# A change to a kernel

A Trainium2 kernel in raw Bass. Each change is traced through the code before it is run; then its result is given, and at the end why.

## The inputs

From the reference program:

~~~python
D_MODEL = 2048
BATCH = 1
SEQ = 256
DEPTH = 2
CTX_LEN = 256
GRID_W = 64
D_MIX = D_MODEL
HEAD_DIM = 128
ATTN_W = D_MIX // 2
N_HEADS = ATTN_W // HEAD_DIM
N_KV_HEADS = 2
GQA_GROUP = N_HEADS // N_KV_HEADS
KV_W = N_KV_HEADS * HEAD_DIM
POOL_W = D_MIX // 4
POOL_WINDOWS = (2, 4, 8, 16)
POOL_GROUPS = len(POOL_WINDOWS)
POOL_GC = POOL_W // POOL_GROUPS
FOURIER_W = D_MIX - ATTN_W - POOL_W
FOURIER_GROUPS = 4
FOURIER_GC = FOURIER_W // FOURIER_GROUPS
OFF_Q = 0
OFF_K = OFF_Q + ATTN_W
OFF_V = OFF_K + KV_W
OFF_POOL = OFF_V + KV_W
OFF_FOURIER = OFF_POOL + POOL_W
OFF_GATE = OFF_FOURIER + FOURIER_W
IN_W = OFF_GATE + D_MIX
Q_BLOCK = 128
ROPE_THETA = 10000.0
AXIS_ROT = HEAD_DIM // 2
EPS = 1e-6
CHUNK = 64
N_EVEN = (DEPTH + 1) // 2
N_ODD = DEPTH // 2
ROPE_THETA_2 = 500000.0
NORM_EPS = 1e-5
A_HEADS = 8
A_HEAD_DIM = 128
A_ROPE_DIM = A_HEAD_DIM // 4
A_NOPE_DIM = A_HEAD_DIM - A_ROPE_DIM
A_V_DIM = 128
A_WIDTH = A_HEADS * A_V_DIM
A_Q_RANK = 512
A_KV_RANK = 256
def setup_inputs(seed=0):
    out = dict(first_inputs(seed))
    for name, value in second_inputs(seed + 1).items():
        if name != "x":
            out[name + "_2"] = value
    return out
def setup_inputs(seed=0):
    import zlib
    import numpy as np
    out = dict(_drawn_inputs(seed))
    spreads = {}
    factors = {'ctx': 2.764,
     'ada_b': 3.637,
     'norm_g': 4.535,
     'q_norm_g': 8.0,
     'k_norm_g': 8.0,
     'pool_scale': 6.022,
     'norm_xattn_2': 8.0,
     'norm_mem_2': 8.0,
     'final_norm_2': 8.079,
     'dsa_cq_norm_2': 3.866,
     'dsa_ckv_norm_2': 8.0,
     'dsa_kidx_norm_2': 3.577,
     'rwkv_w2_2': 3.572,
     'rwkv_a0_2': 3.548,
     'rwkv_k_k_2': 8.0,
     'rwkv_k_a_2': 6.28,
     'rwkv_ln_w_2': 6.966,
     'rwkv_ln_b_2': 7.308,
     's5_lam_re_2': 64.0,
     's5_lam_im_2': 22.056,
     's5_log_dt_2': 25.08,
     's5_b_re_2': 30.808,
     's5_b_im_2': 31.312,
     's5_c_re_2': 30.896,
     's5_c_im_2': 30.944,
     's5_b_glu_2': 39.678,
     'norm_ffn_2': 4.637}
    for name, (base, spread) in spreads.items():
        noise = np.random.default_rng([zlib.crc32(name.encode()), seed]).standard_normal(out[name].shape)
        drawn = base * np.exp(spread * noise) if base else spread * noise
        out[name] = jnp.asarray(drawn.astype(out[name].dtype))
    for name, factor in factors.items():
        out[name] = (out[name] * factor).astype(out[name].dtype)
    return out
~~~

## The kernel

This version passes the check below. Parts that the changes do not touch are left out, as marked.

~~~python
import numpy as np
import concourse.bass as bass
from concourse import mybir
from contextlib import ExitStack
F = mybir.dt.float32
FR = mybir.dt.float32r
I32 = mybir.dt.int32
ACT = mybir.ActivationFunctionType
ALU = mybir.AluOpType
AX = mybir.AxisListType
P = 128
RING = 3
# ... lines 13 to 17 left out
        self.sem, self.n, self.at = sem, 0, {}
    def up(self, key=None, by=1):
        self.n += by
        if key is not None:
            self.at[key] = self.n
        return self.sem, by
    def of(self, key):
        return self.sem, self.at.get(key, 1)
# ... lines 26 to 29 left out
        self.do, self.met = do, {}
    def wait_ge(self, sem, value):
        if value > self.met.get(sem.name, 0):
            self.met[sem.name] = value
            self.do.wait_ge(sem, value)
# ... lines 35 to 40 left out
class Banks:
    def __init__(self, banks):
        self.banks, self.i, self.free = banks, 0, [None] * len(banks)
    def take(self, sig, key):
        j = self.i % len(self.banks)
        self.i += 1
        was, self.free[j] = self.free[j], (sig, key)
        return self.banks[j], (was[0].of(was[1]) if was else (sig.sem, 0))
    def part(self, a, b):
        p = Banks(self.banks[a:b])
        p.free = self.free[a:b]
        return p
# ... lines 53 to 58 left out
def r3(ap, k):
    return ap.rearrange("p (k t) -> p k t", k=k)
class K:
    def __init__(self, nc, ctx, D, at, cat):
# ... lines 63 to 66 left out
        self.act, self.dve, self.gps = sem("act_result"), sem("dve_result"), sem("pool_result")
# ... lines 68 to 73 left out
        self.ps = [ctx.enter_context(nc.psum_tensor(f"ps{i}", [P, 512], F)) for i in range(8)]
# ... lines 75 to 92 left out
        self.sq = [self.scr[:, 1024:2048], self.scr[:, 3072:4096]]
# ... lines 94 to 96 left out
        self.at, self.cat = at, cat
# ... lines 98 to 111 left out
        self.bank = {}
# ... lines 113 to 116 left out
        self.slabs, self.piece, self.raw, self.first, self.out_by = [], [], {}, {}, []
# ... lines 118 to 225 left out
def act_feed(K, to):
    a = K.a
    while K.fed["a"] < to:
# ... lines 229 to 235 left out
        for h in range(kt // n):
            s = slice(h * n, h * n + n)
            a.do.activation(K.parts_of(p)[0][:, s, :], w[:, s, :], ACT.Copy).then_inc(*K.hi.up((p, h)))
def dve_feed(K, to):
    v = K.v
    while K.fed["v"] < to:
# ... lines 242 to 250 left out
        v.do.tensor_tensor(lo[:, s, :], w[:, s, :], hi[:, s, :].bitcast(F), ALU.subtract).then_inc(*K.lo.up(p))
def pool_feed(K, to):
    g = K.g
    while K.fed["g"] < to:
# ... lines 255 to 265 left out
        g.do.tensor_tensor(lo[:, s, :], w[:, s, :], hi[:, s, :].bitcast(F), ALU.subtract).then_inc(*K.lo2.up(p))
def ahead(K, p):
    return p if p in K.stop or p + 1 == len(K.piece) else p + 1
def pe_tile(K, p, op, opkey, freed, side=None, every=4, order=None):
# ... lines 270 to 316 left out
def act_part(K, op, opkey, k, src):
    K.a.do.activation(part(op, 0, k, src), src, ACT.Copy).then_inc(*K.act.up((*opkey, k)))
def dve_part(K, op, opkey, k, src):
    K.v.wait_ge(*K.act.of((*opkey, k)))
    K.v.do.tensor_tensor(part(op, 1, k, src), src, part(op, 0, k, src).bitcast(F), ALU.subtract).then_inc(*K.dve.up((*opkey, k)))
def pe_norm(K, key, kt):
    pe = K.pe
    b, was = K.xb.take(K.act, (*key, "std"))
    K.bank[key] = b
    pe.wait_ge(*was)
    for k in range(kt):
        pe.wait_ge(*(K.dve if k % 2 else K.act).of((*key, "sq", k)))
        t = pe.do.matmul(b[:, 0:256], K.ones, K.sq[k // 4 % 2][:, k % 4 * 256:k % 4 * 256 + 256], start=k == 0, stop=k == kt - 1)
        if k % 4 == 3 or k == kt - 1:
            t.then_inc(*K.prod.up((*key, "sq", k // 4)))
def act_norm_sum(K, key, src, kt, D, eps):
    a = K.a
    for k in range(0, kt, 2):
        if k >= 8:
            a.wait_ge(*K.prod.of((*key, "sq", k // 4 - 2)))
        a.do.activation(K.sq[k // 4 % 2][:, k % 4 * 256:k % 4 * 256 + 256], src(k), ACT.Square).then_inc(*K.act.up((*key, "sq", k)))
    a.wait_ge(*K.prod.of((*key, "sq", (kt - 1) // 4)))
    a.do.activation(K.rstd, K.bank[key][:, 0:256], ACT.Sqrt, bias=K.eps[eps], scale=1.0 / D).then_inc(*K.act.up((*key, "std")))
def dve_norm_sum(K, key, src, kt):
    v = K.v
    for k in range(1, kt, 2):
        if k >= 8:
            v.wait_ge(*K.prod.of((*key, "sq", k // 4 - 2)))
        v.do.tensor_tensor(K.sq[k // 4 % 2][:, k % 4 * 256:k % 4 * 256 + 256], src(k), src(k), ALU.mult).then_inc(*K.dve.up((*key, "sq", k)))
# ... lines 346 to 362 left out
def dve_shifted(K, op, opkey, k, y, shift):
    K.v.wait_ge(*K.act.of((*opkey, k)))
    K.v.do.scalar_tensor_tensor(out=half(op, 1, k), in0=y, scalar=shift(k), in1=half(op, 0, k).bitcast(F), op0=ALU.add,
                                op1=ALU.subtract).then_inc(*K.dve.up((*opkey, k)))
# ... lines 367 to 370 left out
        v.do.scalar_tensor_tensor(out=dst(k), in0=src(k), scalar=gain(k), in1=K.rstd, op0=ALU.mult,
                                  op1=ALU.mult).then_inc(*K.dve.up((*key, "y", k)))
def adder(K, key):
    return K.gps if key in (("nf", 0), ("nf", 1)) else K.dve
def act_square(K, key, k, src, z=0, gain=1.0):
# ... lines 376 to 378 left out
    a.do.activation(K.sqr[z][k % 2] if k else K.acc[z], src, ACT.Square, scale=gain).then_inc(*K.act.up((*key, "sq", k)))
def dve_square(K, key, k, z=0):
    v = K.v
    if k:
        v.wait_ge(*K.act.of((*key, "sq", k)))
# ... lines 384 to 386 left out
def pool_square(K, key, k):
    g = K.g
    g.wait_ge(*K.act.of((*key, "sq", k)))
    if k > 1:
        g.wait_ge(*K.gps.of((*key, "acc", k - 1)))
    g.do.tensor_tensor(K.acc[0], K.acc[0], K.sqr[0][k % 2], ALU.add).then_inc(*K.gps.up((*key, "acc", k)))
def pe_total(K, key, z=0):
    pe = K.pe
    b, was = K.xb.take(K.act, (*key, "std"))
    K.bank[key] = b
# ... lines 397 to 410 left out
    K.a.do.activation(half(op, 0, k), src, ACT.Identity, scale=gain).then_inc(*K.act.up((*opkey, k)))
def dve_scaled(K, op, opkey, k, src, gain):
    K.v.wait_ge(*K.act.of((*opkey, k)))
    K.v.do.scalar_tensor_tensor(out=half(op, 1, k), in0=src, scalar=gain, in1=half(op, 0, k).bitcast(F), op0=ALU.mult,
                                op1=ALU.subtract).then_inc(*K.dve.up((*opkey, k)))
# ... lines 416 to 445 left out
def act_turn(K, h, n, qt):
# ... lines 447 to 450 left out
    a.do.activation(h.pt(n)[:, 0:j, qt * P:(qt + 1) * P], r3(K.bank[h.key("pt", n, qt)][:, 0:h.nk], j),
                    ACT.Copy).then_inc(*K.act.up(h.key("ptc", n, qt)))
# ... lines 453 to 463 left out
def dve_max(K, h, n, qt, mask=None):
# ... lines 465 to 478 left out
def act_exp(K, h, n, qt, masked=False):
# ... lines 480 to 487 left out
    a.do.activation(h.p(n, qt), x, ACT.Exp, bias=st[:, 1:2], scale=SC, accum_out=st[:, 2:3]).then_inc(*K.act.up(h.key("ex", n, qt)))
# ... lines 489 to 498 left out
    K.X = r3(K.place("x1", K.low, 8192), 16)
    K.M = r3(K.place("m", o, 4096), 16)
    K.cst = K.place("const1", o + 4096, 1920)
    o += 4096 + 1920
    con = lambda n: K.cst[:, K.cat[n][0]:K.cat[n][0] + K.cat[n][1]]
    K.cos1, K.sin1, K.perm1, K.csc = con("cos1"), con("sin1"), con("perm1"), con("csc")
    K.cn, K.snneg = r3(con("cn"), 2), r3(con("snneg"), 2)
    ada = K.place("ada", o + 4736, 304)
    K.ada = [ada[:, 96 * i:96 * i + 96].rearrange("p (k s) -> p k s", s=2) for i in range(2)]
    K.sil = ada[:, 0:16]
    K.gsc = ada[:, 192:224].rearrange("p (k s) -> p k s", s=2)
    K.sc, K.sel = ada[:, 224:286], ada[:, 288:290]
    K.fgn = K.sil
    K.KT = r3(K.place("kt", o, 1024), 2)
    K.VT = K.place("vt", o + 1024, 1024).rearrange("p (t d) -> p t d", t=4)
    z = K.place("z", o + 2048, 1920)
    K.qb = [z[:, 256 * i:256 * i + 256] for i in range(3)]
    K.zb = [z[:, 640 * i:640 * i + 640] for i in range(3)]
    K.fw = K.place("fw", o + 3968, 512)
    K.r2 = K.place("r2", o + 4480, 256)
    scr = K.scr
    K.tq = scr[:, 0:256]
    K.tsq = [scr[:, 256:512], scr[:, 512:768]]
    K.row = scr[:, 768:1024]
    K.fb = [scr[:, 1024 + 256 * i:1280 + 256 * i] for i in range(4)]
    K.sg = [scr[:, 3072:3328], scr[:, 3328:3584]]
    K.ub = [scr[:, 2048 + 512 * i:2560 + 512 * i] for i in range(4)]
    K.vb = [scr[:, 1024:1280], scr[:, 1280:1536]]
# ... lines 527 to 570 left out
    K.bank[key] = b
# ... lines 572 to 592 left out
        K.turning = None
# ... lines 594 to 597 left out
        K.turning = K.fills[K.fill[p]]
def before(l, c):
    return (l, c - 1) if c else (0, 23) if l else None
def act_row(K, l, c):
# ... lines 602 to 605 left out
    a.do.activation(K.row, K.bank["ada", l, c][:, 0:256], ACT.Copy).then_inc(*K.act.up(("row", l, c)))
# ... lines 607 to 633 left out
def act_norm1_parts(K, l, s):
# ... lines 635 to 639 left out
    for k in range(16):
        a.wait_ge(*K.dve.of(("n1", l, s, "y", k)))
        a.do.activation(half(K.opa, 0, k), K.M[:, k, :], ACT.Identity, bias=sh(k)).then_inc(*K.act.up(("h", l, s, k)))
# ... lines 643 to 657 left out
        v.do.scalar_tensor_tensor(out=K.M[:, k, :], in0=x_at(K, s)(k), scalar=K.gsc[:, k, s:s + 1], in1=K.rstd, op0=ALU.mult,
                                  op1=ALU.mult).then_inc(*K.dve.up(("n1", l, s, "y", k)))
# ... lines 660 to 779 left out
def act_gates(K, l, s):
    a, p = K.a, K.first["gate", l, s]
    act_feed(K, p)
    for n in range(16):
# ... lines 784 to 787 left out
        a.do.activation(K.sg[n % 2], K.M[:, n, :], ACT.Sigmoid).then_inc(*K.act.up(("gate", l, s, n)))
# ... lines 789 to 800 left out
def act_small(K, what, l, s, n):
# ... lines 802 to 806 left out
    a.do.activation(u[:, 0:w], K.bank[(what + "1", *t)][:, 0:w], ACT.Copy).then_inc(*K.act.up((what + "1", *t)))
# ... lines 808 to 812 left out
    a.do.activation(K.fb[2 + n % 2], K.bank[(what + "2", *t)][:, 0:256], ACT.Copy).then_inc(*K.act.up((what + "2", *t)))
def dve_gates(K, l, s):
    v, p = K.v, K.first["gate", l, s]
    dve_feed(K, p)
    for n in range(16):
        dve_feed(K, ahead(K, p + n))
        dve_sum(K, p + n, K.M[:, n, :]).then_inc(*K.dve.up(("gsum", l, s, n)))
        v.wait_ge(*K.act.of(("gate", l, s, n)))
        v.do.tensor_tensor(K.M[:, n, :], K.M[:, n, :], K.sg[n % 2], ALU.mult).then_inc(*K.dve.up(("gate", l, s, n)))
# ... lines 822 to 837 left out
def dve_small(K, what, l, s, n):
# ... lines 839 to 842 left out
    if what == "pool":
        v.do.scalar_tensor_tensor(out=m, in0=b, scalar=K.col(f"ps{l}", n), in1=m, op0=ALU.mult, op1=ALU.mult).then_inc(*K.dve.up(("pool3", *t)))
# ... lines 845 to 877 left out
    v.do.scalar_tensor_tensor(out=buf, in0=buf, scalar=gain, in1=K.r2, op0=ALU.mult, op1=ALU.mult).then_inc(*K.dve.up(("hnorm", *t, n)))
def dve_rotate(K, t, n, buf):
# ... lines 880 to 885 left out
    v.do.tensor_tensor(buf, buf, K.tq, ALU.add).then_inc(*K.dve.up(("rot", *t, n)))
# ... lines 887 to 940 left out
def act_vturn(K, l, s, n):
    K.a.wait_ge(*K.prod.of(("vv", l, s, n)))
    K.a.do.activation(K.VT[:, 2 * s:2 * s + 2, P * n:P * n + P], r3(K.bank["vv", l, s, n][:, 0:256], 2),
                      ACT.Copy).then_inc(*K.act.up(("vv", l, s, n)))
# ... lines 945 to 996 left out
def pe_heads(K, l, s, h, i):
# ... lines 998 to 1008 left out
    if 0 <= i - 3 < 8:
        n = i - 3
        for qt in range(2):
# ... lines 1012 to 1014 left out
            pe.wait_ge(*K.dve.of((("hnorm" if s else "rot"), *t, n)))
# ... lines 1016 to 1049 left out
def dve_queries(K, l, s):
    v, t, h = K.v, ("q", l, s), heads1(K, l, s)
    for i in range(13):
# ... lines 1053 to 1060 left out
        if 0 <= i - 5 < 8:
            n = i - 5
            v.wait_ge(*K.prod.of(h.key("pv", n)))
            v.do.tensor_tensor(K.M[:, n, :], K.bank[h.key("pv", n)][:, 0:256], K.M[:, n, :], ALU.mult).then_inc(*K.dve.up(h.key("out", n)))
# ... lines 1065 to 1092 left out
def act_wout(K, l, s):
# ... lines 1094 to 1096 left out
    else:
        a.wait_ge(*K.dve.of(("att", l, s, "out", 7)))
        a.do.activation(K.sqr[0][0], K.M[:, 0, :], ACT.Copy).then_inc(*K.act.up("mix0"))
        for k in range(15, -1, -1):
# ... lines 1101 to 1104 left out
            act_part(K, K.opb, ("mix", l, s), k, K.M[:, k, :] if k else K.sqr[0][0])
# ... lines 1106 to 1110 left out
def dve_wout(K, l, s):
    v, p = K.v, K.first["wout", l, s]
    v.wait_ge(*K.dve.of(("att", l, s, "out", 7)))
    if l == 0:
        dve_part(K, K.opa, ("mix", l, s), 7, K.M[:, 7, :])
    else:
        for k in range(15, -1, -1):
            dve_part(K, K.opb, ("mix", l, s), k, K.M[:, k, :] if k else K.sqr[0][0])
# ... lines 1119 to 1121 left out
    elif l:
# ... lines 1123 to 1142 left out
        K.turning = (0, c)
# ... lines 1144 to 1193 left out
def places2(K):
    K.x = r3(K.place("x2", K.low, 4096), 16)
    K.mixw = K.place("mix", K.low + 4096, 4096)
    K.mix = r3(K.mixw, 16)
    o = K.rest
    K.opb = K.place("opb", o, 8192, FR)
    ev = K.place("even", o, 8960)
    K.R, K.KK, K.VV = (r3(ev[:, 2048 * i:2048 * i + 2048], 8) for i in range(3))
    K.LO = r3(ev[:, 6144:6912], 3)
    K.cq, K.ckv, K.kid, K.kro = r3(ev[:, 6912:7936], 4), r3(ev[:, 7936:8448], 2), ev[:, 8448:8704], ev[:, 8704:8960]
    K.spare = ev[:, 6912:8960]
    K.rr, K.omu = K.scr[:, 3072:3328], K.scr[:, 3328:3355]
    K.ht = [K.scr[:, 0:256], K.scr[:, 256:512]]
    q = 12288
    d = K.place("dsa", q + 8192, 7168)
    K.wk = d[:, 0:1024]
    K.ckvT = r3(d[:, 3072:3584], 2)
    K.q8, K.qi = r3(d[:, 1024:3072], 8), r3(d[:, 3584:5632], 8)
    K.SC, K.NEG = r3(d[:, 5632:6144], 2), r3(d[:, 6144:6656], 2)
    K.rot = [d[:, 6656 + 256 * i:6912 + 256 * i] for i in range(2)]
    dc, e = K.mixw[:, 2048:2820], K.scr
    K.dc, K.tab = dc, K.mixw[:, 2820:3844].rearrange("p (a b t) -> p a b t", a=2, b=2)
    K.permA, K.permI, K.inv, K.allow = dc[:, 0:P], dc[:, P:256], dc[:, 256:260], r3(dc[:, 260:772], 2)
    K.an, K.turns, K.iota = (e[:, 512 + 256 * i:768 + 256 * i] for i in range(3))
    K.sqd, K.rsd = [e[:, 1280 + 256 * i:1536 + 256 * i] for i in range(4)], [e[:, 2304 + 256 * i:2560 + 256 * i] for i in range(3)]
    K.sfi, K.wix = e[:, 3360:3362], r3(e[:, 3392:3424], 2)
    w = K.place("rwkv", q, 16384)
    i0 = K.piece[K.first["mixout", 0]][4]
    K.lent = {i0: ("kkn", 3), i0 + 1: ("oc", 3), i0 + 2: ("oc", 3)}
    lora, ra, rb = (K.ring[:, i % RING, :] for i in K.lent)
    eight = lambda a, k: r3(a[:, 512 * k:512 * k + 512], 8)
    K.lwA, K.aaA, K.kkA = ([eight(w, 4 * a + n) for n in range(4)] for a in range(3))
    K.by_chunk = [w[:, 2048 * a:2048 * a + 2048].rearrange("p (n i t) -> p i n t", n=4, i=8) for a in range(3)]
    K.L, K.Wi = w[:, 6144:6656], eight(w[:, 6656:7168], 0)
    K.Wp = w[:, 7168:7688].rearrange("p (i t) -> p i t", i=8)
    u = w[:, 8192:16384]
    K.LW = r3(lora[:, 0:3072], 3)
    K.A, K.RW = ([eight(u[:, a:a + 1024], d) for a in (7168, 0, 1024)] for d in range(2))
    K.BR, K.KA, K.KR = ([eight(u[:, a:a + 1536], d) for a in (2048, 5632)] for d in range(3))
    K.gg = [eight(u, 7 + n) for n in range(4)]
    K.gg_by = u[:, 3584:5632].rearrange("p (n i t) -> p i n t", n=4, i=8)
    K.VTc, K.BTc, K.KTc = ([eight(ra, 2 * a + d) for d in range(2)] for a in range(3))
    K.cmask = ra[:, 3584:4096]
    K.S, K.Ss, K.Rb, K.Ub = [eight(rb, d) for d in range(2)], eight(rb, 2), eight(rb, 3), eight(rb, 4)
    K.Pd, K.Qd, K.X0, K.X1, K.Tt, K.Px, K.oc, K.osq = (eight(K.scr, d) for d in range(8))
    K.rkb, K.T = ([eight(K.spare, 2 * d + a) for d in range(2)] for a in range(2))
    K.kksq = r3(w[:, 6144:8192], 8)
    K.rc = rc = K.place("rwkc", o + 8960, 1920)
    m = lambda d: rc[:, 64 * d:64 * d + 64]
    K.mU, K.mUi, K.u16, K.l16, K.l32, K.l64, K.i64 = (m(d) for d in range(7))
    K.b64, K.ind, K.spread = rc[:, 448:576], rc[:, 576:832].rearrange("p (i h) -> p i h", i=8), rc[0:32, 832:1856]
# ... lines 1245 to 1257 left out
    u5 = K.place("s5u", o, 11056)
    K.U = r3(u5[:, 0:4096], 16)
    K.row5 = [u5[:, 8192 + 1024 * i:9216 + 1024 * i] for i in range(2)]
    K.BT5 = K.row5
    e = u5[:, 10240:11056]
    K.ph5, K.r45, K.lre5, K.lim5, K.fr5, K.fi5 = (e[:, 64 * i:64 * i + 64] for i in range(6))
    K.half5, K.io5 = [e[:, 384:386], e[:, 386:388]], e[:, 456:712]
    f = K.place("s5", q, 16384)
    rot = lambda a, x, n, w: [a[:, x + w * i:x + w * i + w] for i in range(n)]
    z = (K.first["odin"] + 14) % 2 * 4096
    K.TC, K.TB = [K.mixw, f[:, 4096 - z:8192 - z]], [u5[:, 4096:8192], f[:, z:z + 4096]]
    K.an5 = rot(u5, 8192, 2, 512)
    K.K5, K.aq, K.at5 = K.scr[:, 0:1536], K.scr[:, 1536:2048], K.scr[:, 2048:2560]
    K.sq5, K.wv5 = rot(K.scr, 2560, 2, 256), rot(K.scr, 3072, 2, 512)
# ... lines 1272 to 1279 stand in the diff
def pe_evin(K):
    for n in range(35):
        side = None if n else pe_totals(K, ("nf",), ("nm", 0))
        pe_tile(K, K.first["evin"] + n, K.opa, ("nm", 0, "h"), (K.dve, ("evs", n)), side, 6)
        pe_dsa_ahead(K, n)
def shifted(K, n):
    m = 32 if n == 34 else P
    d = (K.R, K.KK, K.VV)[n // 8 - 1][:, n % 8, :] if n < 32 else K.LO[0:m, n - 32, :]
# ... lines 1288 to 1358 left out
def pe_dsa_ahead(K, n):
    pe = K.pe
    if n in (9, 11, 13):
# ... lines 1362 to 1366 left out
        pe.wait_ge(*K.act.of((key, "sq")))
# ... lines 1368 to 1387 left out
def act_dsa_ahead(K, n):
# ... lines 1389 to 1394 left out
    if n in (8, 10, 12):
        key, src, _, _ = dsa_norms(K)[(n - 8) // 2]
        a.wait_ge(*K.dve.of(("evn", {8: 3, 10: 5, 12: 6}[n])))
        for k, x in enumerate(src):
            a.do.activation(K.sqd[k], x, ACT.Square).then_inc(*K.act.up((key, "sq")))
    if n == 20:
        a.wait_ge(*K.load["dsac"].of("dsac"))
        a.wait_ge(*K.prod.of("wix"))
        a.do.activation(K.wix, r3(K.bank["wix"][:, 0:256], 2)[:, :, 32:48], ACT.Copy, scale=1.0 / 32).then_inc(*K.act.up("wix"))
        a.do.activation(K.kro, K.kro, ACT.Copy, scale=K.inv[:, 2:3]).then_inc(*K.act.up("kro"))
    if n in (23, 28):
        i = (n - 23) // 5
        a.wait_ge(*K.dve.of(("angle", i)))
        a.do.activation(dsa_tables(K)[2 * i + 1], K.an, ACT.Sin).then_inc(*K.act.up())
        a.do.activation(K.turns, K.an, ACT.Sin, scale=0.5).then_inc(*K.act.up(("sine", i)))
def dve_dsa_ahead(K, n):
    v, an, y, tab = K.v, K.an, K.turns, dsa_tables(K)
# ... lines 1412 to 1427 left out
    for i in range(2):
        m = n - 19 - 5 * i
        if m == 0:
            v.wait_ge(*K.dve.now())
            v.do.tensor_scalar(an, K.iota, K.sfi[:, 1:2], K.inv[:, i:i + 1], ALU.add, ALU.mult).then_inc(*K.dve.up())
            v.wait_ge(*K.dve.now())
            v.do.tensor_scalar(y, an, float(1 / (2 * np.pi)), MAG, ALU.mult, ALU.add).then_inc(*K.dve.up())
# ... lines 1435 to 1437 left out
        if m in (1, 2):
            for cc in ((C1,), (C2, C3))[m - 1]:
                v.wait_ge(*K.dve.now())
                v.do.scalar_tensor_tensor(out=an, in0=y, scalar=-cc, in1=an, op0=ALU.mult, op1=ALU.add).then_inc(*K.dve.up())
        if m == 3:
            v.wait_ge(*K.dve.now())
            v.do.tensor_scalar(an, an, 3.1415925, -3.1415925, ALU.min, ALU.max).then_inc(*K.dve.up(("angle", i)))
# ... lines 1445 to 1450 left out
    if n in (32, 33):
# ... lines 1452 to 1454 left out
        v.do.tensor_tensor(an, K.bank[key][:, 0:256], sin, ALU.mult).then_inc(*K.dve.up((*key, "sin")))
        v.do.tensor_tensor(buf, buf, cos, ALU.mult).then_inc(*K.dve.up())
        v.wait_ge(*K.dve.now())
        v.do.tensor_tensor(buf, buf, an, ALU.add).then_inc(*K.dve.up((*key, "done")))
def rotated(K):
    return K.rot
# ... lines 1461 to 1599 left out
def act_dsa(K):
# ... lines 1601 to 1603 left out
    a.do.activation(K.ckvT.rearrange("p a b -> p (a b)"), K.bank["ckvT"][:, 0:512], ACT.Copy).then_inc(*K.act.up("ckvT"))
    for n in range(11):
        if n < 8:
            a.wait_ge(*K.prod.of(done_of("qidx", n)))
            a.do.activation(K.qi[:, n, :], K.bank["qidx", n][:, 0:256], ACT.Copy).then_inc(*K.act.up(("qidx", n)))
# ... lines 1609 to 1618 left out
    for n in range(8):
        a.wait_ge(*K.prod.of(done_of("uq", n)))
        a.do.activation(K.q8[:, n, :], K.bank["uq", n][:, 0:256], ACT.Copy).then_inc(*K.act.up(("uq", n)))
# ... lines 1622 to 1624 left out
    for i in range(13):
        if i < 8:
# ... lines 1627 to 1631 left out
            a.do.activation(ql(K, i), K.bank["lat", i][:, 0:512], ACT.Copy).then_inc(*K.act.up(("lat", i)))
# ... lines 1633 to 1638 left out
        if 0 <= i - 3 < 8:
# ... lines 1640 to 1643 left out
            a.do.activation(olat(K, n), K.bank[h.key("pv", n)][:, 0:512], ACT.Copy).then_inc(*K.act.up(("ol", n)))
# ... lines 1645 to 1681 left out
def dve_select(K):
    v = K.v
    def of(qt):
        return K.SC[:, qt, :], K.m8[:, qt, :], *(K.scr[:, 1536 + 1024 * qt + 256 * i:1792 + 1024 * qt + 256 * i] for i in range(4))
    def at(key, qt):
# ... lines 1687 to 1751 left out
def pe_bank(K, banks, key, freed):
    b, was = banks.take(*freed)
    K.bank[key] = b
    K.pe.wait_ge(*was)
    return b
# ... lines 1757 to 1774 left out
def pe_columns(K):
# ... lines 1776 to 1778 left out
    for j in range(4):
        bs = [pe_bank(K, K.wide, ("p" + name, j), (K.act, (name, 2 * j + 1))) for name in ("lw", "aa")]
# ... lines 1781 to 1823 left out
def act_columns(K):
# ... lines 1825 to 1831 left out
    for j in range(4):
        a.wait_ge(*K.prod.of(("pgg", j)))
        for i in range(2):
            a.do.activation(K.gg_by[:, 2 * j + i, :, :], r3(K.bank["pgg", j][:, 256 * i:256 * i + 256], 4),
                            ACT.Copy).then_inc(*K.act.up(("gg", j)))
# ... lines 1837 to 1861 left out
def act_prepare(K, n):
# ... lines 1863 to 1880 left out
    for i in range(8):
        a.do.activation(K.rkb[n % 2][:, i, :], chunk_of(K.R, n)[:, i, :], ACT.Copy, scale=K.col("r_k", i)).then_inc(*K.act.up(("Rr", n)))
# ... lines 1883 to 1929 left out
def act_turned(K, n):
    a = K.a
    for name, dst in (("VT", K.VTc), (None, None), ("BT", K.BTc), ("KT", K.KTc)):
        yield
        if name:
            a.wait_ge(*K.prod.of(("p" + name, n)))
            a.do.activation(dst[n % 2], bank8(K, ("p" + name, n)), ACT.Copy).then_inc(*K.act.up((name, n)))
# ... lines 1937 to 2005 left out
def act_inverse(K, n):
# ... lines 2007 to 2010 left out
    a.do.activation(K.Pd, bank8(K, ("P2", n)), ACT.Copy).then_inc(*K.act.up(("Pd", n, 1)))
    a.do.activation(K.Qd, bank8(K, ("Q2", n)), ACT.Copy).then_inc(*K.act.up(("Qd", n, 1)))
    yield
    a.wait_ge(*K.prod.of(("P4", n)))
    a.do.activation(K.Qd, bank8(K, ("Q4", n)), ACT.Copy).then_inc(*K.act.up(("Qd", n, 2)))
    a.do.activation(K.Pd, bank8(K, ("P4", n)), ACT.Copy).then_inc(*K.act.up(("Pd", n, 2)))
    yield
    a.wait_ge(*K.prod.of(("P4T", n)))
    a.do.activation(K.Qd, bank8(K, ("Q8", n)), ACT.Copy).then_inc(*K.act.up(("Qd", n, 3)))
    yield
    yield
    for j in range(2):
        a.wait_ge(*K.prod.of(("pTt", n, j)))
        a.do.activation(K.Tt, bank8(K, ("pTt", n, j)), ACT.Copy).then_inc(*K.act.up(("Tt", n, j)))
        a.wait_ge(*K.prod.of(("pPx", n, j)))
        a.do.activation(K.Px, bank8(K, ("pPx", n, j)), ACT.Copy).then_inc(*K.act.up(("Px", n, j)))
# ... lines 2027 to 2060 left out
def pe_chunk(K, n):
# ... lines 2062 to 2087 left out
    pe_by_head_onto(K, K.bank["po", n], K.BR[d], K.Ub, last=True).then_inc(*K.prod.up(("po", n)))
    yield
def act_chunk(K, n):
    a = K.a
    for name, dst in (("Rb", K.Rb), ("Ub", K.Ub)):
        a.wait_ge(*K.prod.of(("p" + name, n)))
        a.do.activation(dst, bank8(K, ("p" + name, n)), ACT.Copy).then_inc(*K.act.up((name, n)))
# ... lines 2095 to 2127 left out
def dve_finish(K, n):
# ... lines 2129 to 2134 left out
    v.do.tensor_tensor(oc, bank8(K, ("po", n)), along(K.omean), ALU.subtract).then_inc(*K.dve.up(("oc", n)))
# ... lines 2136 to 2333 left out
def act_xvturn(K, l, n):
    K.a.wait_ge(*K.prod.of(("xv", l, n)))
    K.a.do.activation(K.VX[:, :, P * n:P * n + P], r3(K.bank["xv", l, n][:, 0:256], 2), ACT.Copy).then_inc(*K.act.up(("xv", l, n)))
# ... lines 2337 to 2472 left out
def act_s5_columns(K):
# ... lines 2474 to 2487 left out
    a.do.activation(K.lamT, K.bank["lamT"][0:64, 0:256], ACT.Copy).then_inc(*K.act.up("lamT"))
def dve_s5_columns(K):
# ... lines 2490 to 2549 left out
    tt(fi, fi, x, ALU.subtract)
    tt(fi, fi, ph2, ALU.mult, "fi")
def dve_s5_table(K, j):
# ... lines 2553 to 2560 left out
    if which == "c":
        over = lambda a: a[:, :, None].broadcast_to([P, 64, 16])
        a, b = (over(K.lre5), over(K.lim5)) if j else (over(K.fr5), over(K.fi5))
# ... lines 2564 to 2574 left out
    for c in range(2):
        v.do.tensor_tensor(dst[c], src[c], a, ALU.mult).then_inc(*K.dve.up())
        yield
        for h in range(2):
            s = slice(g // 2 * h, g // 2 * h + g // 2)
# ... lines 2580 to 2582 left out
            v.do.tensor_tensor(dst[c][:, s], dst[c][:, s], T, ALU.add if c else ALU.subtract).then_inc(*K.dve.up(("table", j)))
            yield
def act_s5_pads(K, j):
# ... lines 2586 to 2589 left out
    for u in range(4 * j, 4 * j + 4):
# ... lines 2591 to 2594 left out
        for q in range(2):
# ... lines 2596 to 2601 left out
            a.do.activation(o, i, ACT.Copy, scale=K.half5[which == "b"][:, q:q + 1]).then_inc(*K.act.up(("pad", u)))
# ... lines 2603 to 2619 left out
def pool_s5_rows_back(K):
# ... lines 2621 to 2623 left out
    for c in range(2):
        for r in range(4):
            for q in range(2):
                at = 32 * r + 16 * q
                rows = K.D["s5lam"].rearrange("(m r) (c q t) -> r c q m t", r=4, c=2, q=2)[r, c, q]
                g.do.dma_start(K.row5[c][at:at + 16, :].rearrange("p (m t) -> p m t", m=16),
                               rows[None].broadcast_to([16, 16, 64])).then_inc(*K.load["row5"].up("row5", 16))
# ... lines 2631 to 2682 left out
def pool_odin(K):
    g, p = K.g, K.first["odin"]
# ... lines 2685 to 2700 left out
    for rt in K.rt5:
        g.do.memset(r3(rt, 4)[:, :, 0:1], 0.0).then_inc(*K.gps.up("zeros"))
    pool_s5_angle(K, 1)
    pool_feed(K, p + 15)
def sp_s5_tables(K):
    sp, p = K.sp, K.first["odin"]
# ... lines 2707 to 2711 left out
    sp.wait_ge(*K.prod.of(("z5", 3)))
    load_b(K, sp, 2)
    sp.wait_ge(*K.prod.of(("y5", 3)))
    load_c(K, sp, 2)
    sp.wait_ge(*K.prod.of(("z5", 7)))
    load_b(K, sp, 3)
    sp.wait_ge(*K.prod.of(("y5", 7)))
    load_c(K, sp, 3)
ORDER_K = {0: 2, 3: 3, 6: 1, 9: 0}
def pe_odin(K):
    for n in range(16):
        side = None if n else pe_totals(K, ("nm", 1))
        pe_tile(K, K.first["odin"] + n, K.opa, ("nm", 1, "h"), (K.dve, ("us", n)), side, 6)
# ... lines 2725 to 2733 stand in the diff
    pe = K.pe
    b, was = K.xb.take(K.act, ("K", s))
    K.bank["K", s] = b
    pe.wait_ge(*was)
    pe.wait_ge(*K.load["kc"].of(("kc", s)))
    pe.wait_ge(*K.act.of(("bt", s)))
    C = K.TC[0].rearrange("p (k j c i) -> p k j c i", k=4, j=16, c=2)
    B = K.BT5[s % 2].rearrange("p (c j i) -> p c j i", c=2, j=16)
    for m in range(4):
# ... lines 2743 to 2747 left out
def act_odin(K):
    a, p = K.a, K.first["odin"]
    for n in range(16):
# ... lines 2751 to 2753 left out
        if n in ORDER_K:
            s = ORDER_K[n]
            a.wait_ge(*K.load["bt%d" % (s % 2)].of(("bt", s)))
            a.do.activation(K.BT5[s % 2][:, 512:1024], K.BT5[s % 2][:, 512:1024], ACT.Copy, scale=-1.0).then_inc(*K.act.up(("bt", s)))
        if n - 1 in ORDER_K:
            s = ORDER_K[n - 1]
            a.wait_ge(*K.prod.of(("K", s)))
            a.do.activation(K.K5[:, 384 * s:384 * s + 384], K.bank["K", s][:, 0:384], ACT.Copy).then_inc(*K.act.up(("K", s)))
# ... lines 2762 to 2765 left out
def dve_odin(K):
    v, p, steps = K.v, K.first["odin"], dve_s5(K)
# ... lines 2768 to 2778 left out
def pool_s5_angle(K, m):
# ... lines 2780 to 2783 left out
    else:
        g.wait_ge(*K.gps.of(("angle5", m - 1)))
    four = in_fours(K.io5)[:, :, 0][:, None, None, :].broadcast_to([P, 2, 4, 64])
    turn = of_step(K.ph5, 2 * m, 2)[:, :, :, None].broadcast_to([P, 2, 4, 64])
    g.do.tensor_tensor(K.aq.rearrange("p (d m k) -> p d m k", d=2, m=4), four, turn, ALU.mult).then_inc(*K.gps.up(("turn5", m)))
    g.wait_ge(*K.act.of(("whole5", m)))
    g.do.tensor_scalar(K.at5, K.at5, -MAG, None, ALU.add).then_inc(*K.gps.up())
    g.wait_ge(*K.gps.now())
    if m >= 2:
        g.wait_ge(*K.act.of(("tab", 2 * m - 3)))
    g.do.tensor_tensor(K.an5[m % 2], K.aq, K.at5, ALU.subtract).then_inc(*K.gps.up(("angle5", m)))
def act_s5_whole(K, m):
# ... lines 2796 to 2808 stand in the diff
    a.do.activation(sq, sq, ACT.Square).then_inc(*K.act.up())
    if n >= 3:
        a.wait_ge(*K.dve.of(("w", n - 3)))
    a.do.activation(r3(rt, 4)[:, :, 1:64], of_step(K.r45, n)[:, 0, :, None].broadcast_to([P, 4, 63]), ACT.Copy).then_inc(*K.act.up())
    a.wait_ge(*K.act.now())
# ... lines 2814 to 2820 stand in the diff
        pe_s5_out(K, s, 0)
        if s < 2:
            pe_s5_in(K, s + 2)
        pe_s5_out(K, s, 1)
def pe_s5_in(K, s):
# ... lines 2826 to 2832 stand in the diff
            for c in range(2):
                for q in range(4):
                    q0 = 32 * q
                    t = pe.do.matmul(bs[q][:, 256 * c + 64 * m:256 * c + 64 * m + 64], B[q0:q0 + 32, 3 - r, m, c, :],
                                     K.U[q0:q0 + 32, 4 * s + m, 64 * r:64 * r + 64], start=r + m + c == 0, stop=r + m + c == 7)
# ... lines 2838 to 2844 stand in the diff
    pe.wait_ge(*K.dve.of(("x", 4 * s + 3)))
    pe.wait_ge(*K.gps.of(("x", 4 * s + 3)))
    C = K.TC[s % 2].rearrange("p (k j c i) -> p k j c i", k=4, j=16, c=2)
    direct = K.K5.rearrange("p (m k i) -> p m k i", m=16, k=3)
    for m in (2 * h, 2 * h + 1):
        y = b[:, 256 * (m % 2):256 * (m % 2) + 256]
        for z in range(2):
            for q in range(4):
                pe.do.matmul(y[32 * q:32 * q + 32, 192:256], C[:, 0, 4 * m + q, z, :],
                             K.p5[4 * s % 8 + q][:, 512 * z + 64 * m:512 * z + 64 * m + 64], start=z == 0, stop=z == 1)
# ... lines 2855 to 2859 left out
        for r in range(3):
            for z in range(2):
                for q in range(4):
                    t = pe.do.matmul(y[32 * q:32 * q + 32, 64 * r + 1:64 * r + 64], C[:, r + 1, 4 * m + q, z, :],
                                     K.p5[4 * s % 8 + q][:, 512 * z + 64 * m:512 * z + 64 * m + 63], start=False, stop=r == 2 and z == 1)
    t.then_inc(*K.prod.up(("y5", 4 * s + 2 * h + 1)))
def act_s5(K):
    a = K.a
# ... lines 2868 to 2913 stand in the diff
        if n in (10, 14):
            dve_s5_out(K, n - 8)
            dve_s5_out(K, n - 7)
        yield
    for i in range(10, 16):
        dve_s5_out(K, i)
def dve_s5_out(K, i):
    v = K.v
    v.wait_ge(*K.prod.of(("y5", i // 2 * 2 + 1)))
    v.do.scalar_tensor_tensor(out=K.U[:, i, :], in0=K.U[:, i, :], scalar=K.col("sd", i),
                              in1=K.bank["y5", i // 4, i // 2 % 2][:, 256 * (i % 2):256 * (i % 2) + 256],
                              op0=ALU.mult, op1=ALU.add).then_inc(*K.dve.up(("u5", i)))
def pool_s5(K):
    g = K.g
    slab_split(K, g, K.first["odin"] + 15)
# ... lines 2929 to 2938 stand in the diff
def pe_glu(K):
    for n in range(16):
        pe_tile(K, K.first["glu"] + n, K.opa, ("gl",), (K.dve, ("gls", n)))
def act_glu(K):
    a, p = K.a, K.first["glu"]
    a.wait_ge(*K.prod.of(("y5", 15)))
    a.wait_ge(*K.dve.of(("u5", 15)))
    act_feed(K, p)
# ... lines 2947 to 2953 left out
def dve_glu(K):
    v, p = K.v, K.first["glu"]
    v.wait_ge(*K.prod.of(("y5", 15)))
# ... lines 2957 to 2969 left out
def dve_last(K):
# ... lines 2971 to 2974 left out
    for i in range(4):
        s = slice(4 * i, 4 * i + 4)
        v.do.tensor_tensor(K.mix[:, s, :], K.mix[:, s, :], K.rstd[:, None, :].broadcast_to([P, 4, 256]),
# ... lines 2978 to 3024 left out
def pool_program(K):
# ... lines 3026 to 3037 left out
    g.wait_ge(*K.prod.of(("y5", 15)))
# ... lines 3039 to 3046 left out
def program(nc, D, out, at, cat):
    with ExitStack() as ctx:
        k = K(nc, ctx, D, at, cat)
# ... lines 3050 to 3103 left out
def host_arrays(inp):
# ... lines 3105 to 3112 left out
    for l in L:
        cols += [(f"ada_b{l}", col(inp["ada_b"][l])), (f"norm_g{l}", col(inp["norm_g"][l])),
                 (f"qg{l}", col(inp["q_norm_g"][l])), (f"kg{l}", col(inp["k_norm_g"][l])),
                 (f"ps{l}", col(inp["pool_scale"][l]))]
    cols += [("fg", col(inp["final_norm_g"]))]
    host_arrays2(inp, o, cols)
    at, n = {}, 0
    for k, v in cols:
        at[k] = (n, v.shape[1])
# ... lines 3122 to 3133 left out
    return o, at, cat
def host_consts2():
    c = {}
    n = np.arange(256)
    c["iota"] = np.broadcast_to(n.astype(np.float32), (P, 256))
# ... lines 3139 to 3238 left out
def kernel(**inputs):
# ... lines 3240 to 3243 left out
    arrays, at, cat = host_arrays({n: _np.asarray(v) for n, v in inputs.items()})
# ... lines 3245 to 3254 left out
~~~

## The check

Each version is built for the chip and then run in the instruction-level simulator with its race detector on. The run must end, and the outputs must be finite and agree with the reference within bounds. A version can fail by a data race, a semaphore race, a deadlock, NaN or inf, wrong values, a read of memory that it has not written, or a refusal by the build. The simulator fills memory that was never written with NaN and refuses most reads of bytes that still belong to an earlier tile. The race detector takes semaphore waits and drains, with what follows from them, as order. Queue order serves between TensorE's matmuls and transposes, except in the row-tile case below; on another engine it does not order a compute instruction's write after an earlier compute instruction's read, whatever the distance. It also counts as data races, when nothing orders them, two engines on one PSUM bank and 32-partition quadrant, reads included; two matmuls from different row tiles of one tiling mode into one bank and quadrant; and two Pool instructions in which different Q7 cores both read or both write the same 16 partitions, the cores being counted from each operand's start partition. A wait on an engine's compute instruction covers its earlier compute instructions. Most reads of SBUF or PSUM bytes last written under another tensor's name are refused, padding included.

## Change 1, to the kernel above

~~~diff
--- before.py
+++ after.py
@@ -1272,8 +1272,8 @@
     i0 = K.piece[K.first["glu"]][4]
     K.lent5 = (i0 + 1, i0 + 2)
     ra, rb = (K.ring[:, i % RING, :] for i in K.lent5)
-    K.cs5, K.rt5 = rot(ra, 0, 3, 768), rot(ra, 2304, 3, 256)
-    K.m5 = [ra[:, 3072:4096], u5[:, 9216:10240]]
+    K.cs5, K.rt5 = rot(ra, 0, 3, 768) + [u5[:, 9216:9984]], rot(ra, 2304, 3, 256)
+    K.m5 = [ra[:, 3072:3584], ra[:, 3584:4096]]
     K.p5 = rot(rb, 0, 4, 1024) + rot(f, 8192, 4, 1024)
 def xb(K, i):
     return K.x[:, i, :]
@@ -2725,9 +2725,8 @@
         if n in ORDER_K:
             pe_s5_direct(K, ORDER_K[n])
         if n == 12:
-            at = K.ps.index(K.bank["tile", K.first["odin"] + 10])
-            K.z5b = Banks([K.ps[i] for i in (3, 4, 5, 6, 7, at)])
-            K.y5b = Banks([K.ps[i] for i in range(3) if i != at])
+            last = [K.bank["tile", K.first["odin"] + n] for n in (10, 11, 12)]
+            K.z5b, K.y5b = Banks(K.ps[3:8] + last[0:2]), Banks(last[2:3])
             K.pe.wait_ge(*K.act.of(("K", 0)))
             pe_s5_in(K, 0)
 def pe_s5_direct(K, s):
@@ -2796,13 +2795,13 @@
     K.a.wait_ge(*K.gps.of(("turn5", m)))
     K.a.do.activation(K.at5, K.aq, ACT.Copy, scale=1.0, bias=MAG).then_inc(*K.act.up(("whole5", m)))
 def act_s5_tables(K, n):
-    a, an, sq, c, rt = K.a, K.an5[n // 2 % 2][:, 256 * (n % 2):256 * (n % 2) + 256], K.sq5[n % 2], K.cs5[n % 3], K.rt5[n % 3]
+    a, an, sq, c, rt = K.a, K.an5[n // 2 % 2][:, 256 * (n % 2):256 * (n % 2) + 256], K.sq5[n % 2], K.cs5[n % 4], K.rt5[n % 3]
     a.wait_ge(*K.gps.of(("angle5", n // 2)))
     if n < 3:
         a.wait_ge(*K.gps.of("zeros"))
-    else:
-        a.wait_ge(*K.dve.of(("p", n - 3)))
-        a.wait_ge(*K.gps.of(("p", n - 3)))
+    elif n >= 4:
+        a.wait_ge(*K.dve.of(("p", n - 4)))
+        a.wait_ge(*K.gps.of(("p", n - 4)))
     a.do.activation(c[:, 256:512], an, ACT.Sin, scale=-6.283185).then_inc(*K.act.up())
     a.do.activation(sq, an, ACT.Sin, scale=3.1415925).then_inc(*K.act.up())
     a.wait_ge(*K.act.now())
@@ -2814,7 +2813,7 @@
     a.do.activation(c[:, 0:256], sq, ACT.Copy, scale=-2.0, bias=1.0).then_inc(*K.act.up())
     a.do.activation(c[:, 512:768], sq, ACT.Copy, scale=2.0, bias=-1.0).then_inc(*K.act.up(("tab", n)))
 def pe_s5(K):
-    K.pe.wait_ge(*K.dve.of(("u", 13)))
+    K.pe.wait_ge(*K.dve.of(("u", 14)))
     pe_s5_in(K, 1)
     K.pe.wait_ge(*K.dve.of(("u", 15)))
     for s in range(4):
@@ -2826,7 +2825,9 @@
     pe = K.pe
     pe.wait_ge(*K.load[LOADED_B[s]].of(("tb", s)))
     pe.wait_ge(*K.dve.of(("u", 4 * s + 3)))
-    bs = [pe_bank(K, K.z5b, ("z5", 4 * s + q), (K.dve, ("m1", 4 * s + q))) for q in range(4)]
+    bs = [pe_bank(K, K.z5b, ("z5", 4 * s + q), (K.dve, ("p", 4 * s + q))) for q in range(4)]
+    if s:
+        pe.wait_ge(*K.act.of(("w", 4 * s - 4)))
     B = K.TB[s % 2].rearrange("p (k m c t) -> p k m c t", k=4, m=4, c=2)
     for r in range(4):
         for m in range(4):
@@ -2838,7 +2839,7 @@
     t.then_inc(*K.prod.up(("z5", 4 * s + 3)))
 def pe_s5_out(K, s, h):
     pe = K.pe
-    b = pe_bank(K, K.y5b, ("y5", s, h), (K.dve, ("u5", 4 * s + 2 * h + 1)))
+    b = pe_bank(K, K.z5b if (s, h) == (3, 1) else K.y5b, ("y5", s, h), (K.dve, ("u5", 4 * s + 2 * h + 1)))
     pe.wait_ge(*K.act.of(("K", 0)))
     if s:
         pe.wait_ge(*K.load["tc%d" % (s % 2)].of(("tc", s)))
@@ -2868,46 +2869,57 @@
     for n in range(3, 16):
         if n % 2 == 0:
             act_s5_whole(K, n // 2)
+        act_s5_rows(K, n - 3)
         act_s5_tables(K, n)
+    for n in (13, 14, 15):
+        act_s5_rows(K, n)
     for i in range(16):
         a.wait_ge(*K.dve.of(("u5", i)))
         a.do.activation(K.U[:, i, :], K.U[:, i, :], ACT.Gelu_apprx_tanh).then_inc(*K.act.up(("gelu", i)))
+def act_s5_rows(K, n):
+    K.a.wait_ge(*K.dve.of(("p", n)))
+    if n >= 2:
+        K.a.wait_ge(*K.gps.of(("p", n - 2)))
+    K.a.do.activation(K.wv5[n % 2], K.bank["z5", n][:, 0:512], ACT.Copy).then_inc(*K.act.up(("w", n)))
 def slab_split(K, e, p):
     e.wait_ge(*K.hi.of((p, 1)))
     e.wait_ge(*K.lo.of(p))
     e.wait_ge(*K.lo2.of(p))
 def dve_s5(K):
     v = K.v
-    for n in range(17):
+    for n in range(18):
+        m = n - 1
         if n < 16:
-            c, b, M = K.cs5[n % 3], K.bank["z5", n][:, 0:512], K.m5[n % 2]
+            c, b, M = K.cs5[n % 4], K.bank["z5", n][:, 0:512], K.m5[n % 2]
+            over = lambda a: a[:, None, :].broadcast_to([P, 2, 256])
             v.wait_ge(*K.prod.of(("z5", n // 4 * 4 + 3)))
             v.wait_ge(*K.act.of(("tab", n)))
-            v.do.tensor_tensor(M[:, 512:1024], b, c[:, 256:768], ALU.mult).then_inc(*K.dve.up(("m2", n)))
-            v.do.tensor_tensor(M[:, 0:512], b, c[:, 0:512], ALU.mult).then_inc(*K.dve.up(("m1", n)))
-        yield
-        m = n - 1
+            v.do.tensor_tensor(r3(M, 2), r3(b, 2), over(c[:, 256:512]), ALU.mult).then_inc(*K.dve.up(("m2", n)))
+        if 0 <= n - 2:
+            x = K.p5[(n - 2) % 8]
+            v.wait_ge(*K.dve.of(("p", n - 2)))
+            v.do.tensor_tensor(x[:, 0:256], x[:, 0:256], x[:, 256:512], ALU.add).then_inc(*K.dve.up(("x", n - 2)))
+        if n < 16:
+            v.wait_ge(*K.dve.of(("m2", n)))
+            v.do.tensor_tensor(r3(b, 2), r3(b, 2), over(c[:, 0:256]), ALU.mult).then_inc(*K.dve.up(("m1", n)))
+        yield
         if 0 <= m < 16:
-            wv, rt, M = K.wv5[m % 2], K.rt5[m % 3], K.m5[m % 2]
-            v.wait_ge(*K.dve.of(("zz", m)))
-            if m >= 2:
-                v.wait_ge(*K.gps.of(("p", m - 2)))
+            w, rt = K.bank["z5", m][:, 0:512], K.rt5[m % 3]
             for o in range(2):
-                v.do.tensor_tensor_scan(wv[:, 256 * o:256 * o + 256], rt, M[:, 512 * o:512 * o + 256], 0.0, ALU.mult, ALU.add).then_inc(*K.dve.up(("w", m)))
+                h = slice(256 * o, 256 * o + 256)
+                v.wait_ge(*K.dve.of(("zz", m, o)))
+                v.do.tensor_tensor_scan(w[:, h], rt, w[:, h], 0.0, ALU.mult, ALU.add).then_inc(*K.dve.up(("w", m)))
         if n < 16:
-            M = K.m5[n % 2].rearrange("p (o h t) -> p o h t", o=2, h=2)
             v.wait_ge(*K.dve.of(("m1", n)))
-            v.do.tensor_tensor(M[:, :, 0], M[:, :, 0], M[:, :, 1], ALU.subtract).then_inc(*K.dve.up(("zz", n)))
+            v.do.tensor_tensor(b[:, 0:256], b[:, 0:256], M[:, 256:512], ALU.subtract).then_inc(*K.dve.up(("zz", n, 0)))
+            v.do.tensor_tensor(b[:, 256:512], b[:, 256:512], M[:, 0:256], ALU.add).then_inc(*K.dve.up(("zz", n, 1)))
         if 0 <= m < 16:
             v.wait_ge(*K.dve.of(("w", m)))
             if m == 0:
                 slab_split(K, v, K.first["odin"] + 15)
             if m >= 8:
                 v.wait_ge(*K.prod.of(("y5", m // 4 * 4 - 5)))
-            v.do.tensor_tensor(K.p5[m % 8][:, 0:512], wv, K.cs5[m % 3][:, 0:512], ALU.mult).then_inc(*K.dve.up(("p", m)))
-            x = K.p5[m % 8]
-            v.wait_ge(*K.dve.of(("p", m)))
-            v.do.tensor_tensor(x[:, 0:256], x[:, 0:256], x[:, 256:512], ALU.add).then_inc(*K.dve.up(("x", m)))
+            v.do.tensor_tensor(K.p5[m % 8][:, 0:512], w, K.cs5[m % 4][:, 0:512], ALU.mult).then_inc(*K.dve.up(("p", m)))
         if n in (7, 11, 15):
             dve_s5_out(K, n - 7)
             dve_s5_out(K, n - 6)
@@ -2929,10 +2941,10 @@
     for n in range(16):
         if n % 2 and (n + 3) // 2 < 8:
             pool_s5_angle(K, (n + 3) // 2)
-        g.wait_ge(*K.dve.of(("w", n)))
+        g.wait_ge(*K.act.of(("w", n)))
         if n >= 8:
             g.wait_ge(*K.prod.of(("y5", n // 4 * 4 - 5)))
-        g.do.tensor_tensor(K.p5[n % 8][:, 512:1024], K.wv5[n % 2], K.cs5[n % 3][:, 256:768], ALU.mult).then_inc(*K.gps.up(("p", n)))
+        g.do.tensor_tensor(K.p5[n % 8][:, 512:1024], K.wv5[n % 2], K.cs5[n % 4][:, 256:768], ALU.mult).then_inc(*K.gps.up(("p", n)))
         x = K.p5[n % 8]
         g.wait_ge(*K.gps.of(("p", n)))
         g.do.tensor_tensor(x[:, 512:768], x[:, 512:768], x[:, 768:1024], ALU.add).then_inc(*K.gps.up(("x", n)))
~~~

### Trace

1. The diff, hunk by hunk.
 - a: `K.cs5` gains a fourth slot `u5[:, 9216:9984]`. `K.m5` becomes two 512-wide halves, ra 3072:3584 and 3584:4096.
 - b: `z5b` has 7 banks (ps3..7 and the banks of tiles 10 and 11). `y5b` has one bank, tile 12's.
 - c: tables use `cs5[n % 4]` and wait on dve and pool "p" of n-4.
 - d: the wait before `pe_s5_in(K, 1)` moves from u13 to u14.
 - e: z5 banks are freed by dve `("p", ...)`, plus act `("w", 4s-4)`.
 - f: y5(3,1) takes a z5b bank.
 - g: act gets `act_s5_rows`, copying the bank into `wv5`.
 - h: `dve_s5` works in place in PSUM, runs 18 trips, and delays x by one trip.
 - i: pool waits on act w and uses `cs5[n % 4]`.

2. Hunk a, space. In ra, cs5 covers 0:2304, rt5 2304:3072 and m5 3072:4096, with no overlap. In u5, `an5` is 8192:9216, so 9216:9984 touches only `row5[1]`/`BT5[1]`. PE reads BT5[1] in the direct matmuls for s=3 and s=1 (n=3, 6). Act writes the new slot first in `act_s5_tables(3)`, after `a.wait_ge(*K.prod.of(("K", s)))` for every s, the last with s=0 at n=10. Act fills all 768 columns before any read, under the name "s5u".

3. Hunks b and d: do the new `Banks`, which start with no wait, collide with tiles? Takes by index: z0..3 → 0..3; z4..7 → 4,5,6,0; z8..11 → 1,2,3,4; z12..15 → 5,6,0,1; y5(3,1) → 2. in(0) uses ps3..6, as before. in(1) uses ps7, the tile 10/13 bank, the tile 11/14 bank and ps3 again. The old code's `range(3)` fits a three-bank rotation. Dve u14 covers the reads of tiles 13 and 14, and y5b (tiles 12/15) follows the u15 wait. The rotation itself is in unprinted lines. The comprehension's `n` does not leak.

4. Hunk e: is act's copy of a bank ordered before PE overwrites it? s=1 reuses z0 and waits w0. s=2 reuses z1..z4 and waits w4. s=3 reuses z5..z8 and waits w8. y5(3,1) reuses z9: the bank wait is dve p9 only, which does not cover act w9. However, the matmuls come after `pe.wait_ge(*K.gps.of(("x", 4 * s + 3)))`, here x15, and pool reached it through act w15. Closed by that line.

5. Bank conflicts between dve and act. Act reads bank n after `K.a.wait_ge(*K.dve.of(("p", n)))`. Dve's last access to that bank is p(n), since x touches only p5. Among the z5 banks dve meanwhile works on n+1 and n+2, different banks. Dve m2(n) starts only after prod z5 for the whole group of four.

6. Arithmetic. With c = [C, S, -C], the old code formed zr·C − zi·S and zr·S + zi·C. The new M = [zr·S, zi·S] and b = [zr·C, zi·C]. `b[:, 0:256] - M[:, 256:512]` gives the first, and `b[:, 256:512] + M[:, 0:256]` gives the second. p and pool p keep their products.

7. Operand rules. m2, m1, zz, the scan and p each have one PSUM input. The Trainium skill's PSUM page says that a VectorE instruction may take at most one tensor from PSUM and may write 4-byte dtypes there. All are fp32. Pool reads `wv5`, which is SBUF. The scan in place reads and writes the same element positions. VectorE writes leave the written bits alone, but the next user's first matmul has start true (`r + m + c == 0`), and the other columns then overwrite before they accumulate.

8. Dve against itself. m1(n) overwrites b, read by m2(n): the wait on m2 closes it. zz waits m1. Each scan half waits its `("zz", m, o)`. p waits w, whose key holds the second scan's value. m2(n) overwrites M, read by zz(n-2): queue order would not serve, but in trip n-1 the scan waits both zz(n-2, 0) and (n-2, 1). x(n-2) waits p(n-2).

9. Shared buffers. `wv5[n%2]` is written by act and read only by pool p; `K.gps.of(("p", n - 2))` closes it. Its first write follows dve p0, which carries dve's earlier history in those bytes. cs5[n%4] was read by dve m2, m1, p and pool p of n-4, all waited. Table n=3 needs no such wait, as its slot is fresh. rt5 still waits w(n-3). Pool reads table n after act w(n), issued after tab n. p5 reuse at m=8..11 waits y5 3, at 12..15 y5 7.

10. Deadlock, first trips: in(1) needs p0 and w0. p0 comes in dve trip 1, needing z0..3 and tab 0, 1. w0 is in act's n=3, then tab 3. Pool n=0 finishes, and pool n=1 issues turn5 2; act n=4 takes whole(2) before rows(1), while pool waits whole5 2 and then w1. No cycle. Generally whole(k) at act 2k needs pool n=2k-4 done, whose w came at act 2k-1.

11. Middle trips with one y5 bank. PE order is out(0,0), in(2), out(0,1), out(1,0), in(3), out(1,1). out(0,0) needs x3 (dve trip 5). in(2) needs p4, w4. out(0,1) needs u5 1: dve trip 7. p8 at trip 9 needs y5 3, available. Trip 10 gives u5 3; out(1,0) then needs x7 (trip 9) and pool x7. w7 at act 10 needs p7 and pool p5. in(3) needs p8, w8, and w8 needs pool p6. Trip 11 gives u5 5, out(1,1) yields y5 7, and p12 at trip 13 proceeds.

12. Last trips. Trip 14 gives u5 7. out(2,0) needs x11 (trip 13) and pool x11, from w11 at act 14. Trip 15 gives u5 9, then out(2,1). x15 is issued in trip 17, so range 18 is needed. After it dve issues u5 10 and 11, which free the bank for out(3,0), then 12 to 15. out(3,1) needs only p9 for its bank. How `dve_odin` advances the generator is in left-out lines.

13. After the stage: `act_glu` waits y5 15 and u5 15 before making the glu operand, so PE's later tile writes follow all dve and act reads. Pool's feeds of the glu weights follow `g.wait_ge(*K.prod.of(("y5", 15)))`.

14. Weighing. No fault appears in the printed lines. The riskiest new access is PE rewriting a z5 bank which act copies. It is closed by `pe.wait_ge(*K.act.of(("w", 4 * s - 4)))`, and for y5(3,1) by the pool x15 wait. What remains is the unprinted tile-bank rotation and generator pacing. The forecast is a pass.

Verdict before the run: it passes the check (chance of passing: 85 in 100).

### Result

The version passed the check. It also gave the right result on a Trainium2 chip.

## Why change 1 passed

A near version failed with a data race:

~~~text
PsumBankConflict: PSUM bank conflict (core 0): DVE READ(ps3) and the earlier Activation READ(ps3) both use PSUM bank 3, partitions 0-31, and nothing orders them: the earlier instruction is Activation instruction #1911 and engine DVE is only synchronized with Activation instructions through #1904.
Prior Instruction I-28496 : ACT Activation wait:S[dve_result]>=2240 out=[dt.float32@scr_55_set+3072:[[4096, 128], [1, 512]]] in=[dt.float32@ps3_set:[[512, 128], [1, 512]], 0, 1, 0] func=ActivationFunctionType.Copy  update:S[act_result]++1
[cut]
~~~

From that version to this one:

~~~diff
--- before.py
+++ after.py
@@ -2878,5 +2878,5 @@
         a.do.activation(K.U[:, i, :], K.U[:, i, :], ACT.Gelu_apprx_tanh).then_inc(*K.act.up(("gelu", i)))
 def act_s5_rows(K, n):
-    K.a.wait_ge(*K.dve.of(("w", n)))
+    K.a.wait_ge(*K.dve.of(("p", n)))
     if n >= 2:
         K.a.wait_ge(*K.gps.of(("p", n - 2)))
~~~

The rule, from the check and the message, is that two engines may not use one PSUM bank and quadrant unordered, two reads included. The Trainium skill's PSUM page reports that collision on trn2 as well.

The change makes DVE work in place in bank `z5` n, while ACT copies the same bank into `K.wv5[n % 2]`. DVE's last access there is the `("p", n)` multiply, which reads `w`. The line that keeps ACT behind it is `K.a.wait_ge(*K.dve.of(("p", n)))`.

The near version waited on `("w", n)`, the scans, so the copy and the `("p", n)` multiply could both read the bank. Its message shows an ACT Copy from ps3 to scr+3072, which is `K.wv5[0]`, so n is even. ps3 is slot 0 of the seven in `z5b` and holds n = 0, 7 and 14, so the pair is n = 0 or 14. It is likely the first, and the DVE read is likely the `("p", 0)` multiply.

On the other side, PE rewrites a copied bank only after `pe.wait_ge(*K.act.of(("w", 4 * s - 4)))`. For y5(3,1) the pool `x` wait serves.

The trace in hindsight. The forecast was right. Step 5 decided it: it put ACT's read after `("p", n)` and named that as DVE's last access to the bank. Step 4 closed PE's reuse. Its counts hold on recount: z8..z11 reuse z1..z4, z12..z15 reuse z5..z8, and y5(3,1), the seventeenth take, reuses z9. Step 3 rested on the left-out tile rotation, and step 12 on the left-out pacing of the generator. The pass settles both for the simulator. The chip's result was right too. Step 14 called PE's reuse the riskiest access, but the near version's failure was the pair of step 5.

To carry over. When a second engine starts to copy a PSUM bank that another engine works on in place, find the other engine's last access to the bank, plain reads included, and check that the copy and that access are ordered, not only the copy and the last write.
